# A change to a kernel

A Trainium2 kernel in raw Bass. Each change is traced through the code before it is run; then its result is given, and at the end why.

## The inputs

From the reference program:

~~~python
D_MODEL = 1024
BATCH = 1
SEQ = 256
DEPTH = 4
N_MIXERS = 3
HEAD_DIM = 64
PLE_DIM = 256
D_FF = 4 * D_MODEL
NORM_EPS = 1e-6
NEG_INF = -1e30
Q_BLOCK = 128
REL_BUCKETS = 32
REL_MAX_DIST = 128
REL_HEADS = D_MODEL // HEAD_DIM
DA_HEADS = D_MODEL // (2 * HEAD_DIM)
DA_IN = 3 * D_MODEL
NSA_HEADS = D_MODEL // HEAD_DIM
NSA_KV_GROUPS = 4
NSA_GROUP_SIZE = NSA_HEADS // NSA_KV_GROUPS
NSA_CMP_LEN = 32
NSA_CMP_STRIDE = 16
NSA_CMP_HIDDEN = 256
NSA_SEL_LEN = 64
NSA_TOP_N = 16
NSA_WINDOW = 512
NSA_Q_CHUNK = 64
NSA_FORCE_SCORE = 1e4
NSA_KV_DIM = NSA_KV_GROUPS * HEAD_DIM
NSA_IN = NSA_HEADS * HEAD_DIM + 6 * NSA_KV_DIM + 3 * NSA_HEADS
FOX_HEADS = D_MODEL // HEAD_DIM
FOX_IN = 3 * D_MODEL + FOX_HEADS
N_DA = (DEPTH + 2) // 3
N_NSA = (DEPTH + 1) // 3
N_FOX = DEPTH // 3
DEPTH_2 = 2
D_FF_2 = 2816
SSD_EXPAND = 2
SSD_D_INNER = SSD_EXPAND * D_MODEL
SSD_HEAD_DIM = 64
SSD_HEADS = SSD_D_INNER // SSD_HEAD_DIM
SSD_GROUPS = 4
SSD_HPG = SSD_HEADS // SSD_GROUPS
def setup_inputs(seed=0):
    out = dict(first_inputs(seed))
    for name, value in second_inputs(seed + 1).items():
        if name != "x":
            out[name + "_2"] = value
    return out
def setup_inputs(seed=0):
    import zlib
    import numpy as np
    out = dict(_drawn_inputs(seed))
    spreads = {}
    factors = {'da_subln': 2.905,
     'ln_ffn1_2': 8.0,
     'ln_mix_2': 7.162,
     'conv_b_2': 30.361,
     'd_skip_2': 28.112,
     'ssd_norm_2': 39.371,
     'q_lora_norm_2': 8.0,
     'kv_lora_norm_2': 8.0,
     'q_norm_2': 8.0,
     'k_norm_2': 8.0,
     'ln_ffn2_2': 8.0}
    for name, (base, spread) in spreads.items():
        noise = np.random.default_rng([zlib.crc32(name.encode()), seed]).standard_normal(out[name].shape)
        drawn = base * np.exp(spread * noise) if base else spread * noise
        out[name] = __import__('jax').numpy.asarray(drawn.astype(out[name].dtype))
    for name, factor in factors.items():
        out[name] = (out[name] * factor).astype(out[name].dtype)
    return out
~~~

## The kernel

This version passes the check below. Parts that the changes do not touch are left out, as marked.

~~~python
import math
from contextlib import ExitStack, contextmanager
import numpy as np
import concourse.bass as bass
from concourse import mybir
from concourse.alu_op_type import AluOpType as ALU
F32 = mybir.dt.float32
F32R = mybir.dt.float32r
I32 = mybir.dt.int32
ACT = mybir.ActivationFunctionType
AX = mybir.AxisListType
P = 128
D = 1024
S = 256
NT = S // P
DC = D // P
# ... lines 17 to 28 left out
O_Z, O_XBC, O_DT, O_CQ, O_CKV, O_KR, O_G = 0, 2048, 5120, 5152, 5664, 5920, 5984
# ... lines 30 to 32 left out
        self.eng, self.n, self.per, self.i, self.last = eng, {}, {}, None, None
        self.m = 0
    def adds(self, s, k=1):
        self.n[s] = self.n.get(s, 0) + k
        self.last = s
        return k
    def skip(self, s, k=1):
        self.n[s] = self.n.get(s, 0) + k
    def sofar(self, s, back=0):
        v = self.n.get(s, 0) - back
        if self.i is not None and self.per.get(s, 0):
            return self.i * self.per[s] + v
        return v
    def next(self, s, k=1):
        self.skip(s, k)
        return self.sofar(s)
# ... lines 49 to 64 left out
def shape_constants():
# ... lines 66 to 81 left out
    mask = np.concatenate([np.zeros((P, P), np.float32), tri], axis=1)
# ... lines 83 to 111 left out
def build(nc, d, out, stop=None):
    ctx = ExitStack()
    with ctx:
        sb = lambda n, s, dt=F32: ctx.enter_context(nc.sbuf_tensor(n, s, dt))
        sem = lambda n: ctx.enter_context(nc.semaphore(n))
# ... lines 117 to 120 left out
        yT = sb("yT", [P, DC, S])
        ahl = sb("ahl", [P, DC, 2, S], F32R)
        ah, al = ahl[:, :, 0, :], ahl[:, :, 1, :]
        ar = sb("ar", [P, 14336])
        ar_r = sb("ar_r", [P, 4096], F32R)
        ident = sb("ident", [P, P])
        ones = sb("ones", [P, P])
        cinv = sb("cinv", [P, 32])
        mask = sb("mask", [P, S])
# ... lines 130 to 133 left out
        ps = ctx.enter_context(nc.psum_tensor("ps", [P, 8, 512], F32))
# ... lines 135 to 139 left out
        s_mm = sem("s_mm")
        s_md = sem("s_md")
        s_wd = sem("s_wd")
# ... lines 143 to 157 left out
        s_d = sem("s_d")
        s_u = sem("s_u")
        s_uh = sem("s_uh")
# ... lines 161 to 170 left out
        s_ol = sem("s_ol")
# ... lines 172 to 184 left out
        s_sc = sem("s_sc")
        s_scd = sem("s_scd")
        s_mx = sem("s_mx")
        s_e = sem("s_e")
        s_pt = sem("s_pt")
        s_pc = sem("s_pc")
# ... lines 191 to 240 left out
        s_km = sem("s_km")
# ... lines 242 to 262 left out
        s_cp = sem("s_cp")
        s_ct = sem("s_ct")
        s_cc = sem("s_cc")
        s_cv = sem("s_cv")
        s_vb = sem("s_vb")
# ... lines 268 to 273 stand in the diff
            v = t[:, at:at + n]
            if len(shape) == 2:
                return v
            names = "abcd"[:len(shape) - 1]
            return v.rearrange(f"p ({' '.join(names)}) -> p {' '.join(names)}", **{c: s for c, s in zip(names[1:], shape[2:])})
        qk = view(ar, 0, [P, DC, 2, S])
        vv = view(ar, 4096, [P, NT, D])
        bias = view(ar, 6144, [P, H64, S])
        scb = view(ar, 10240, [P, 2, 2, 384])
        ptb = [view(ar, 11776, [P, 2, 384]), view(ar, 13568, [P, 2, 384])]
        otmp = view(ar, 12544, [P, 2, 2, P])
        orow = yT[:, :, :].rearrange("p c t -> p (c t)").rearrange("p (q n) -> p q n", q=NT)
# ... lines 286 to 294 left out
        bank = lambda b: ps[:, b, :].rearrange("p (g t) -> p g t", g=2)
# ... lines 296 to 300 left out
        def load(E, parts, size, least=P * 8):
# ... lines 302 to 330 left out
        def dve_lo_half(E, part):
# ... lines 332 to 335 left out
            nc.vector.tensor_tensor(wl[:, n, c], raw[:, n, c], wh[:, n, c].bitcast(F32), ALU.subtract).then_inc(done, E.adds(done))
            E.m += part
        def sp_wide(E, w, cols, kc=DC):
# ... lines 339 to 351 left out
        def sp_mlp(E, w1, w2):
            n = w1.shape[1] // S
            strip = lambda u: sp_cols(E, w1[:, S * u:S * u + S], S, DC)
# ... lines 355 to 360 left out
        def sp_glu(E, w13, w2, between=None):
# ... lines 362 to 382 left out
        def dve_lo(E):
            n = E.m
            if n >= len(sizes):
                return
            E.m += 1
            slot = n % NS
            E.eng.wait_ge(s_hi, n + 1)
            nc.vector.tensor_tensor(wl[:, slot, 0:sizes[n]], raw[:, slot, 0:sizes[n]], wh[:, slot, 0:sizes[n]].bitcast(F32), ALU.subtract).then_inc(s_lo, E.adds(s_lo))
        def pe_block(E, cols, kc):
            n = E.m
            E.m += 1
            E.eng.wait_ge(s_lo, n + 1)
            return n, wv(wh, n % NS, cols, kc), wv(wl, n % NS, cols, kc)
        def ends(E, n, last, s):
            last.then_inc(s, E.adds(s))
            read[n] = (s, E.n[s])
        def mm3(o, wa, wb, xa, xb, start, stop):
            nc.tensor.matmul(o, wa, xa, start=start, stop=False)
            nc.tensor.matmul(o, wa, xb, start=False, stop=False)
            return nc.tensor.matmul(o, wb, xa, start=False, stop=stop)
        def pe_T(E, xa, xb, b0, s, cols=S, kc=DC, k0=0, first=True, final=True, width=S, between=None):
            n, a, b = pe_block(E, cols, kc)
            nm = cols // P
# ... lines 406 to 425 left out
        def pe_wide(E, b0, s, between=None, at=DC - 1):
# ... lines 427 to 447 left out
        def pe_pair(E, b0, s, after=None, xa=ah, xb=al, first=True, final=True, s2=None, high=True, highs=DC):
# ... lines 449 to 472 left out
        def pe_rows(E, xa, xb, out, s, cols=512, kcs=(4, 4)):
# ... lines 474 to 490 left out
        def pe_sums(E, pair, pairs, b, at=0):
# ... lines 492 to 521 left out
        def pe_added_sums(E, b, s=s_qv):
# ... lines 523 to 526 left out
        def act_square(E, pair, src, s=s_sq):
# ... lines 528 to 532 left out
        r8, nr2 = view(sm, 252, [P, 2]), view(sm, 254, [P, 2])
# ... lines 534 to 540 left out
        def dve_score_root(E):
            E.eng.wait_ge(s_rt, E.sofar(s_rt))
            nc.vector.tensor_scalar(r8, r2, 0.125, None, ALU.mult).then_inc(s_d, E.adds(s_d))
        def act_normed(E, nch, b, oh, mid=0, hi=0):
# ... lines 545 to 552 left out
        def dve_normed(E, src, gcol, nch, b, oh, ol, mid=0, lo=0):
# ... lines 554 to 557 left out
            def low(c):
                E.eng.wait_ge(s_oh, E.next(s_oh))
                nc.vector.tensor_tensor(ol[:, c, :], tn[:, c, :], oh[:, c, :].bitcast(F32), ALU.subtract).then_inc(s_ol, E.adds(s_ol))
# ... lines 561 to 568 left out
        def act_scaled(E, gcol, squares=True, his=(), chunks=range(DC), freed=False):
            for c in chunks:
# ... lines 571 to 576 left out
                if gcol is None:
                    nc.scalar.activation(ah[:, c, :], xT[:, c, :], ACT.Copy).then_inc(s_oh, E.adds(s_oh))
                else:
                    nc.scalar.activation(ah[:, c, :], xT[:, c, :], ACT.Copy, scale=gcol(c)).then_inc(s_oh, E.adds(s_oh))
                if squares and c % 2:
                    act_square(E, c // 2, xT[:, c - 1:c + 1, :], s_qd)
        def dve_scaled(E, gcol, c):
            E.eng.wait_ge(s_oh, E.next(s_oh))
            if gcol is None:
                nc.vector.tensor_tensor(al[:, c, :], xT[:, c, :], ah[:, c, :].bitcast(F32), ALU.subtract).then_inc(s_ol, E.adds(s_ol))
            else:
                nc.vector.scalar_tensor_tensor(out=al[:, c, :], in0=xT[:, c, :], scalar=gcol(c), in1=ah[:, c, :].bitcast(F32),
                                               op0=ALU.mult, op1=ALU.subtract).then_inc(s_ol, E.adds(s_ol))
        ssq = view(sm, 616, [P, NT, 2])
        def act_rows_post(E, gcol, squares, ahead):
# ... lines 592 to 596 left out
            def square(q, h):
                E.eng.wait_ge(s_mm, E.next(s_mm))
                nc.scalar.activation(sq[:, 4 * q + 2 * h:4 * q + 2 * h + 2, :], bank(4 + 2 * q + h), ACT.Square, accum_out=ssq[:, q, h:h + 1]).then_inc(s_yq, E.adds(s_yq))
            def part(q):
                E.eng.wait_ge(s_yq, E.sofar(s_yq))
                nc.scalar.activation(ssq[:, q, 0:1], ssq[:, q, 0:1], ACT.Identity, scale=1.0 / D, bias=epsc).then_inc(s_yh, E.adds(s_yh))
            def root(q):
                E.eng.wait_ge(s_yh, E.sofar(s_yh))
                E.eng.wait_ge(s_yq, E.sofar(s_yq))
                nc.scalar.activation(std[:, q:q + 1], ssq[:, q, 1:2], ACT.Sqrt, scale=1.0 / D, bias=ssq[:, q, 0:1]).then_inc(s_yd, E.adds(s_yd))
# ... lines 607 to 612 left out
            nc.scalar.activation(orow[:, 1, 0:512], ps[:, 6, :], ACT.Copy, scale=r2[:, 1:2]).then_inc(s_ywa, E.adds(s_ywa))
# ... lines 614 to 619 left out
        def dve_rows_post(E, post, gcol, ahead, squares):
# ... lines 621 to 625 left out
            for q in range(NT):
                E.eng.wait_ge(s_yd, E.next(s_yd))
                nc.vector.reciprocal(r2[:, q:q + 1], std[:, q:q + 1]).then_inc(s_yk, E.adds(s_yk))
# ... lines 629 to 642 left out
        def pe_row_chunks(E, b):
            for c in (2 * b, 2 * b + 1):
                for q in range(NT):
                    o = ps[:, 6 + b % 2, (c % 2) * S + q * P:(c % 2) * S + (q + 1) * P]
                    last = nc.tensor.transpose(o, orow[:, q, c * P:(c + 1) * P], ident[:, :])
            last.then_inc(s_yt, E.adds(s_yt))
        def pe_rows_turned(E):
            E.eng.wait_ge(s_ywa, E.next(s_ywa))
            E.eng.wait_ge(s_ywd, E.next(s_ywd, 3))
            for b in range(2):
                pe_row_chunks(E, b)
# ... lines 654 to 661 stand in the diff
                    if u == 0 and q == 1:
                        E.eng.wait_ge(s_od, E.sofar(s_od))
                        if added is not None:
                            E.eng.wait_ge(s_ca, added)
                    t = slice(q * P, (q + 1) * P)
                    for h in range(2):
                        for k in range(2):
                            w = slice(512 * h, 512 * h + 512)
                            last = mm3(ps[:, 4 + 2 * q + h, :], ah[:, 2 * u + k, t], al[:, 2 * u + k, t], a[:, k, w], b[:, k, w],
# ... lines 671 to 673 left out
                ends(E, blk, last, s_mm if u == 3 else s_wd)
                if u == 0 and late is not None:
                    late()
                if u == 1:
                    pe_p_rows(E)
# ... lines 679 to 681 left out
        def pe_down(E, u, n, s, after=None):
            E.eng.wait_ge(s_hl, E.next(s_hl))
            blk, a, b = pe_block(E, D, 2)
# ... lines 685 to 695 left out
        def pe_down_rows(E, u, n, s, ring=4, glu=False):
# ... lines 697 to 700 left out
            blk, a, b = pe_block(E, D, 2)
# ... lines 702 to 783 left out
        def pe_p_rows(E):
            n, a, b = pe_block(E, S, NT)
            for at, t in enumerate((a, b)):
                for c in range(2):
                    for q in range(NT):
                        last = nc.tensor.transpose(bank(at)[:, c, q * P:(q + 1) * P], t[:, q, c * P:(c + 1) * P].bitcast(F32), ident[:, :])
            ends(E, n, last, s_pt0)
        def pe_embed(E, s, mid=None):
# ... lines 792 to 881 left out
        def pe_glu(E, s_up, final=False, high=True):
# ... lines 883 to 924 left out
        def act_glu(E, final=False):
# ... lines 926 to 986 left out
        def dve_added(E, scale, gcol=None, los=(0, 0, 0, 1), s=s_x, ready=s_md, b0=4):
# ... lines 988 to 999 left out
        v4 = vv.rearrange("p q (j n) -> p q j n", n=P)
        o4 = orow.rearrange("p q (j n) -> p q j n", n=P)
        nm, sums, rs = view(sm, 616, [P, 2, 2, 2]), view(sm, 624, [P, 4, 2, 2]), view(sm, 640, [P, 2, 2, 2])
# ... lines 1003 to 1006 left out
        COLS = ((0, P), (P, 384))
        AHEAD = ((("k", 1),), (("v", 1), ("q", 2)), (("k", 2),), (("v", 2), ("q", 3)), (("k", 3),), (("v", 3),), (), ())
        FIRST = (("q", 0), ("k", 0), ("v", 0), ("q", 1))
        LATER = tuple(s for turn in AHEAD for s in turn)
        def pe_strip(E, kind, b, m, blk, s=s_mm):
            n, wa, wb = blk
            o = ps[:, b, m * S:(m + 1) * S]
            c = slice(m * P, (m + 1) * P)
            for k in range(DC):
                if kind == "v":
                    last = mm3(o, ah[:, k, c], al[:, k, c], wa[:, k, :], wb[:, k, :], m == 0 and k == 0, m == 1 and k == DC - 1)
                else:
                    last = mm3(o, wa[:, k, c], wb[:, k, c], ah[:, k], al[:, k], m == 0 and k == 0, m == 1 and k == DC - 1)
            if m:
                ends(E, n, last, s)
        def act_strip(E, kind, i, b, rooted="k", hi=True):
            if kind in rooted:
                E.skip(s_kd)
            else:
                E.eng.wait_ge(s_mm, E.next(s_mm))
                if kind == "v":
                    for q in range(NT):
                        last = nc.scalar.activation(vv[:, q, S * i:S * i + S], bank(b)[:, q, :], ACT.Copy, scale=r2[:, q:q + 1])
                    last.then_inc(s_ev, E.adds(s_ev))
                else:
                    nc.scalar.activation(qk[:, 2 * i:2 * i + 2, 0, :], bank(b), ACT.Copy).then_inc(s_ev, E.adds(s_ev))
            if hi:
                act_hi(E)
        stb = st[:, :].unsqueeze(1).to_broadcast([P, 2, S])
        def dve_strip(E, kind, i, b):
            E.eng.wait_ge(s_km, E.next(s_km))
            nc.vector.tensor_tensor(qk[:, 2 * i:2 * i + 2, "qk".index(kind), :], bank(b), stb, ALU.mult).then_inc(s_kd, E.adds(s_kd))
        def pe_scores(E, score, j, scd):
            if j >= 2:
                E.eng.wait_ge(s_scd, scd + j - 1)
            for c in range(2):
                for q, (a, b) in enumerate(COLS):
                    mm = score(j, c, slice(q * P, (q + 1) * P), slice(0, b - a), ps[:, 2 * (j % 2) + c, a:b])
            mm.then_inc(s_sc, E.adds(s_sc))
        def evictions(E, rooted):
            evicted, n = {}, {s_ev: E.n.get(s_ev, 0), s_kd: E.n.get(s_kd, 0)}
# ... lines 1048 to 1052 left out
        def pe_attention_strips(E, score, value, wide, evicted, scd, rooted="k", tail=None):
            n, e, pc, od = 8, *(E.n.get(s, 0) for s in (s_e, s_pc, s_od))
            order = FIRST + LATER
            def turn(j):
                E.eng.wait_ge(s_e, e + j + 1)
                if j:
                    E.eng.wait_ge(s_pc, pc + j)
                for c in range(2):
                    for t in range(3):
                        mm = nc.tensor.transpose(ps[:, 4 + c, t * P:(t + 1) * P], scb[:, j % 2, c, t * P:(t + 1) * P], ident[:, :])
                    if c == 0 and j + 2 >= n:
                        mm.then_inc(s_th, E.adds(s_th))
                mm.then_inc(s_pt, E.adds(s_pt))
            def values(j):
                if j + 2 >= n:
                    E.eng.wait_ge(s_ph, E.next(s_ph))
                else:
                    E.eng.wait_ge(s_pc, pc + j + 1)
# ... lines 1071 to 1074 left out
                if j % 2 == 0:
                    E.eng.wait_ge(*evicted["v", j // 2])
                for c in range(2):
                    if c and j + 2 >= n:
                        E.eng.wait_ge(s_pc, pc + j + 1)
# ... lines 1080 to 1082 left out
                    mm = nc.tensor.matmul(o[:, P:P + wide], ptb[j % 2][:, c, 2 * P:], value(j, c, 1), start=False, stop=True)
                mm.then_inc(s_o, E.adds(s_o))
            def begun(s):
                E.eng.wait_ge(*evicted[order[order.index(s) - 1]])
                blk = pe_block(E, S, DC)
# ... lines 1088 to 1091 left out
            for j in range(n):
                if j + 1 < n - 1:
                    if j % 2:
                        E.eng.wait_ge(*evicted["q", (j + 1) // 2])
                        E.eng.wait_ge(*evicted["k", (j + 1) // 2])
                    pe_scores(E, score, j + 1, scd)
                if AHEAD[j]:
                    blk = begun(AHEAD[j][0])
                turn(j)
                if j + 3 == n:
                    pe_scores(E, score, n - 1, scd)
                if j + 2 >= n and tail is not None:
                    tail(j + 2 - n, od)
                if AHEAD[j]:
                    ended(AHEAD[j][0], blk)
                values(j)
                if len(AHEAD[j]) > 1:
                    blk = begun(AHEAD[j][1])
                    ended(AHEAD[j][1], blk)
            for s in (s_e, s_pc, s_od):
                E.skip(s, n)
# ... lines 1113 to 1126 stand in the diff
                    nc.scalar.activation(ptb[j % 2][:, 0, :], ps[:, 4, 0:384], ACT.Copy).then_inc(s_ph, E.adds(s_ph))
                    E.eng.wait_ge(s_pt, E.next(s_pt))
                    nc.scalar.activation(ptb[j % 2][:, 1, :], ps[:, 5, 0:384], ACT.Copy).then_inc(s_pc, E.adds(s_pc))
                    return
                E.eng.wait_ge(s_pt, E.next(s_pt))
                nc.scalar.activation(ptb[j % 2][:, :, :], ps[:, 4:6, 0:384], ACT.Copy).then_inc(s_pc, E.adds(s_pc))
            def square(j):
# ... lines 1134 to 1136 left out
                for q in range(NT):
                    act = nc.scalar.activation(osq[:, j % 2, q, :], o4[:, q, j, :], ACT.Square, accum_out=hs[:, 8 * q + j:8 * q + j + 1])
# ... lines 1139 to 1142 left out
            for j in range(n):
# ... lines 1144 to 1147 left out
                if j + 2 >= n and tail is not None:
                    tail(j + 2 - n)
                if j >= deep and j not in early:
                    probs(j)
                if callable(strips):
                    strips(j)
                else:
                    for kind, i in AHEAD[j]:
                        act_strip(E, kind, i, 7, rooted, hi=j != n - 3)
                if squares and j + 2 == n:
                    probs(n - 1)
# ... lines 1159 to 1161 left out
                    square(j - 1)
                    middle()
            if squares:
                square(n - 2)
# ... lines 1166 to 1188 stand in the diff
                nc.vector.reciprocal(r, sums[:, j % 4]).then_inc(s_d, E.adds(s_d))
                E.eng.wait_ge(s_d, E.sofar(s_d))
                if kind == "da":
                    nc.vector.tensor_scalar(r[:, 1, :], r[:, 1, :], lamn[:, lamL[0]:lamL[0] + 1], None, ALU.mult).then_inc(s_d, E.adds(s_d))
                    E.eng.wait_ge(s_d, E.sofar(s_d))
                if kind == "nsa":
# ... lines 1195 to 1198 left out
                rb = r.unsqueeze(3).to_broadcast([P, 2, NT, wide])
# ... lines 1200 to 1203 left out
                if kind == "da":
                    nc.vector.tensor_tensor(otmp[:, :, :, :], src, rb, ALU.mult).then_inc(s_d, E.adds(s_d))
                    E.eng.wait_ge(s_d, E.sofar(s_d))
                    nc.vector.tensor_tensor(o4[:, :, j, :], otmp[:, 0], otmp[:, 1], ALU.add).then_inc(s_od, E.adds(s_od))
                elif kind == "nsa" and j >= 8:
                    if j > 8:
                        E.eng.wait_ge(s_oa, j - 8)
# ... lines 1211 to 1226 stand in the diff
                    scaled(j + 1)
                if j >= deep and j + 2 < n:
                    scaled(j + 2)
                if j in post:
# ... lines 1231 to 1233 left out
                if callable(strips):
                    strips(j)
                    if j + 1 == deep:
                        scaled(j + 2)
                else:
                    if j + 3 == n:
                        if middle is not None:
                            middle()
                        scaled(n - 1)
                    lows = len(AHEAD[j - 1] if j else FIRST[3:])
                    for _ in range(min(lows, 1) if j + 2 != n else 0):
# ... lines 1245 to 1254 left out
        def pe_scores_heads(keys_of, fox=False):
            def score(j, c, qs, keys, o):
# ... lines 1257 to 1267 left out
        def pe_turn_tail(E):
            def tail(i, od):
                E.eng.wait_ge(s_od, od + 4 + 2 * i)
                for b in ((0, 1), (2,))[i]:
                    pe_turn_bank(E, b, orow)
            def late():
                pe_turn_bank(E, 3, orow)
            return tail, late
        def act_turn(E, scale=1.0, oh=None, banks=range(4)):
            oh = ah if oh is None else oh
            for b in banks:
                E.eng.wait_ge(s_tp, E.next(s_tp))
                for c in (2 * b, 2 * b + 1):
                    sc = scale(c) if callable(scale) else scale
                    last = nc.scalar.activation(oh[:, c, :], bank(b)[:, c % 2, :], ACT.Copy, scale=sc)
                last.then_inc(s_uh, E.adds(s_uh))
        def dve_turn(E, scale=1.0, oh=None, ol=None, banks=range(4)):
            oh, ol = (ah, al) if oh is None else (oh, ol)
            for b in banks:
                E.eng.wait_ge(s_uh, E.next(s_uh))
                for c in (2 * b, 2 * b + 1):
                    sc = scale(c) if callable(scale) else scale
                    last = nc.vector.scalar_tensor_tensor(out=ol[:, c, :], in0=bank(b)[:, c % 2, :], scalar=sc, in1=oh[:, c, :].bitcast(F32),
                                                          op0=ALU.mult, op1=ALU.subtract)
                last.then_inc(s_ol, E.adds(s_ol, 2))
# ... lines 1293 to 1319 left out
        def act_first(E):
            e = E.eng
            e.dma_start(ident[:, :], d["c_ident"]).then_inc(s_in, 16)
# ... lines 1323 to 1327 left out
        def sp_consts(E):
# ... lines 1329 to 1332 left out
            e.dma_start(mask[:, :], d["c_mask"]).then_inc(s_const, 16)
# ... lines 1334 to 1485 left out
        def sp_qkv(E, w, between=None, narrow=None):
# ... lines 1487 to 1497 left out
        def pe_first(E, b, s=s_mm):
            blk = pe_block(E, S, DC)
# ... lines 1500 to 1504 left out
        def pe_value_strip(E, b):
            pe_added_sums(E, 3)
            blk = pe_block(E, S, DC)
# ... lines 1508 to 1510 left out
        def pe_da(E, layer):
            evicted, scd = evictions(E, "k"), E.n.get(s_scd, 0)
            score = pe_scores_heads(lambda j: qk[:, j, 1, :])
# ... lines 1514 to 1523 left out
            if layer == 0:
# ... lines 1525 to 1527 left out
                E.eng.wait_ge(*evicted["q", 0])
                E.eng.wait_ge(*evicted["k", 0])
                pe_scores(E, score, 0, scd)
                E.eng.wait_ge(s_mixa, E.next(s_mixa, 2))
            else:
                blk = pe_block(E, S, DC)
                pe_strip(E, "q", 7, 0, blk)
                E.eng.wait_ge(*evicted["q", 0])
                E.eng.wait_ge(*evicted["k", 0])
# ... lines 1537 to 1567 left out
        def act_subln(E, half):
            E.eng.wait_ge(s_hn, E.sofar(s_hn))
            h = h3[:, :, 4 * half:4 * half + 4]
            nc.scalar.activation(h, h, ACT.Sqrt, scale=1.0 / P, bias=epsc).then_inc(s_mixa, E.adds(s_mixa))
            E.skip(s_mix, 2)
        def dve_subln(E, half):
            E.eng.wait_ge(s_mixa, E.next(s_mixa))
            h = h3[:, :, 4 * half:4 * half + 4]
            nc.vector.reciprocal(h, h).then_inc(s_d, E.adds(s_d))
            E.eng.wait_ge(s_d, E.sofar(s_d))
            E.eng.wait_ge(s_od, E.sofar(s_od))
            for b in (2 * half, 2 * half + 1):
                o, r = o4[:, :, 2 * b:2 * b + 2, :], h3[:, :, 2 * b:2 * b + 2]
                nc.vector.tensor_tensor(o, o, r.unsqueeze(3).to_broadcast([P, NT, 2, P]), ALU.mult).then_inc(s_mix, E.adds(s_mix))
# ... lines 1582 to 1596 left out
        def pe_narrow(E, cols, kc, xa, xb, b, s):
# ... lines 1598 to 1600 left out
            for k in range(kc):
                c = slice(k * cols, k * cols + P)
                last = mm3(ps[:, b, 0:S], wh[:, n % NS, c], wl[:, n % NS, c], xa[:, k], xb[:, k], k == 0, k == kc - 1)
            ends(E, n, last, s)
        def pe_fox(E):
            evicted, scd = evictions(E, "qk"), E.n.get(s_scd, 0)
            score = pe_scores_heads(lambda j: qk[:, j, 1, :], True)
            pe_pair(E, 0, s_km)
            pe_added_sums(E, 3)
            pe_narrow(E, 16, 8, ah, al, 2, s_km)
            pe_spread(E, 3, s_rs)
            pe_first(E, 6)
            E.eng.wait_ge(s_st, E.next(s_st))
            pe_first(E, 7, s_km)
            E.skip(s_mix)
            E.skip(s_mixa)
# ... lines 1617 to 1626 stand in the diff
            nc.scalar.activation(fn[0:H64, :], fn[0:H64, :], ACT.Exp).then_inc(s_a, E.adds(s_a))
            E.eng.wait_ge(E.last, E.sofar(E.last))
            nc.scalar.activation(fn[0:H64, :], fn[0:H64, :], ACT.Ln, bias=1.0).then_inc(s_mixa, E.adds(s_mixa))
        def act_fox(E):
            act_std(E, DC, 3)
            act_strip(E, "q", 0, 0, "qk")
            act_strip(E, "k", 0, 1, "qk")
            E.eng.wait_ge(s_rs, E.next(s_rs))
# ... lines 1635 to 1643 stand in the diff
                E.eng.wait_ge(s_d, E.sofar(s_d))
                nc.vector.tensor_tensor(fpk, fpk, ident[:, at:at + 16:2], ALU.add).then_inc(s_d, E.adds(s_d))
            nc.vector.tensor_scalar(fcl[:, :], mask[:, :], 0.0, None, ALU.mult)
            E.eng.wait_ge(s_d, E.sofar(s_d))
            nc.vector.tensor_copy(fsel[:, :, :], fpk.unsqueeze(2).to_broadcast([P, 8, P])).then_inc(s_d, E.adds(s_d))
# ... lines 1649 to 1651 left out
            h = slice(0, H64)
            dve_strip(E, "q", 0, 0)
            dve_strip(E, "k", 0, 1)
            E.eng.wait_ge(s_km, E.next(s_km))
# ... lines 1656 to 1663 left out
            nc.vector.tensor_tensor(fm[h, :], fm[h, :], fn[h, :], ALU.subtract).then_inc(s_d, E.adds(s_d))
# ... lines 1665 to 1668 left out
            E.eng.wait_ge(E.last, E.sofar(E.last))
            for at in (0, 64):
                nc.vector.tensor_copy(fcl[at:at + H64, :], fc[h, :]).then_inc(s_d, E.adds(s_d))
            E.eng.wait_ge(E.last, E.sofar(E.last))
            for at in (32, 96):
# ... lines 1674 to 1682 stand in the diff
        gat = [view(ar, at, [P, 16, 60]) for at in (10240, 11200)]
        otn = view(ar, 12544, [P, 2, NT, 64])
        gur = [view(ar, 5840, [P, S]), view(ar, 13280, [P, S])]
        gu, gz, ge = (view(ar, 5120 + 240 * k, [P, 2, 2, 60]) for k in range(3))
        pc = qk.rearrange("p (g v) a t -> p g v a t", v=2)[:, :, 0, 1, :].rearrange("p s (h n) -> p s h n", n=32)
# ... lines 1688 to 1692 left out
        yf = yT[:, :, :].rearrange("p c t -> p (c t)")
# ... lines 1694 to 1697 left out
        def sp_nsa(E):
            w = d["nsa_w_in"][0]
            E.eng.wait_ge(s_x, 8)
            strip = lambda at: sp_cols(E, w[:, at:at + S], S, DC)
# ... lines 1702 to 1714 left out
        def pe_nsa(E):
            for name in NSA_EV:
                nsa_ev[name] = E.next(s_ev)
            scd, e, pcs, od = (E.n.get(s, 0) for s in (s_scd, s_e, s_pc, s_od))
            score = pe_scores_heads(lambda j: qk[:, 2 * (j % 8 // 2) + j // 8, 1, :])
            value = lambda j, c, t: (vsel if j < 8 else vwin)[:, t, j % 8, :]
            def evicted(name):
                E.eng.wait_ge(s_ev, nsa_ev[name])
            def hidden(n, b0):
                for h in range(2):
                    blk, a, b = pe_block(E, S, DC)
# ... lines 1726 to 1755 left out
            def turn(j):
                E.eng.wait_ge(s_e, e + j + 1)
                if j:
                    E.eng.wait_ge(s_pc, pcs + j)
                for c in range(2):
                    for t in range(3):
                        mm = nc.tensor.transpose(ps[:, 4 + c, t * P:(t + 1) * P], scb[:, j % 2, c, t * P:(t + 1) * P], ident[:, :])
                mm.then_inc(s_pt, E.adds(s_pt))
            def values(j):
                E.eng.wait_ge(s_pc, pcs + j + 1)
                if j:
                    E.eng.wait_ge(s_od, od + j)
                for c in range(2):
                    o = ps[:, 6, c * S:(c + 1) * S]
                    nc.tensor.matmul(o[:, 0:64], ptb[j % 2][:, c, 0:P], value(j, c, 0), start=True, stop=True)
                    nc.tensor.matmul(o[:, P:P + 64], ptb[j % 2][:, c, P:2 * P], value(j, c, 0), start=True, stop=False)
                    mm = nc.tensor.matmul(o[:, P:P + 64], ptb[j % 2][:, c, 2 * P:], value(j, c, 1), start=False, stop=True)
                mm.then_inc(s_o, E.adds(s_o))
            pe_pair(E, 0, s_km)
            pe_added_sums(E, 3)
            blk = pe_block(E, S, DC)
# ... lines 1777 to 1791 left out
            blk = None
            for j in range(16):
# ... lines 1794 to 1799 left out
                if j in (0, 2, 4, 5):
# ... lines 1801 to 1804 left out
                    blk = pe_block(E, S, DC)
# ... lines 1806 to 1816 left out
                elif j == 6:
                    evicted("kwin")
                    blk = pe_block(E, S, DC)
# ... lines 1820 to 1855 left out
            def late():
# ... lines 1857 to 1967 left out
        def dve_nsa(E):
# ... lines 1969 to 2008 left out
            def added(i):
# ... lines 2010 to 2457 left out
            def low(c):
                E.eng.wait_ge(s_oh, E.next(s_oh))
                nc.vector.tensor_tensor(ol[:, c, :], tn[:, at + c, :], oh[:, c, :].bitcast(F32), ALU.subtract).then_inc(s_ol, E.adds(s_ol))
# ... lines 2461 to 2633 left out
        def pe_mla(E, layer):
# ... lines 2635 to 2699 left out
            def scores(j):
                if j >= 2:
                    E.eng.wait_ge(s_scd, scd + j - 1)
                for product in (score_nope, score_rope):
                    for q, (a, b) in enumerate(COLS):
                        for c in range(2):
                            mm = product(j, c, q, a, b)
                mm.then_inc(s_sc, E.adds(s_sc))
            def turn(j):
                E.eng.wait_ge(s_e, e + j + 1)
                for c in range(2):
                    for t in range(3):
                        mm = nc.tensor.transpose(ps[:, 4 + c, t * P:(t + 1) * P], scb[:, j % 2, c, t * P:(t + 1) * P], ident[:, :])
                mm.then_inc(s_pt, E.adds(s_pt))
            def values(j):
                E.eng.wait_ge(s_pc, pc + j + 1)
                if j:
                    E.eng.wait_ge(s_od, od + j)
                for c in range(2):
                    o = ps[:, 6, c * S:(c + 1) * S]
                    nc.tensor.matmul(o[:, 0:P], ptb[0][:, c, 0:P], vm[:, 0, j, c, :], start=True, stop=True)
                    nc.tensor.matmul(o[:, P:S], ptb[0][:, c, P:2 * P], vm[:, 0, j, c, :], start=True, stop=False)
                    mm = nc.tensor.matmul(o[:, P:S], ptb[0][:, c, 2 * P:], vm[:, 1, j, c, :], start=False, stop=True)
                mm.then_inc(s_o, E.adds(s_o))
# ... lines 2724 to 2743 left out
            def banks(m):
# ... lines 2745 to 2764 left out
        def act_mla(E, layer, gcol):
# ... lines 2766 to 2825 left out
            def probs():
                E.eng.wait_ge(s_pt, E.next(s_pt))
                nc.scalar.activation(ptb[0][:, :, :], ps[:, 4:6, 0:384], ACT.Copy).then_inc(s_pc, E.adds(s_pc))
# ... lines 2829 to 2920 left out
        def dve_mla(E, layer, gcol):
# ... lines 2922 to 2951 left out
            def scaled(j):
                E.eng.wait_ge(s_sc, E.next(s_sc))
                for c in range(2):
                    for q, (a, b) in enumerate(COLS):
                        k = 8 * q + 2 * j + c
                        op = nc.vector.scalar_tensor_tensor(out=scb[:, j % 2, c, a:b], in0=ps[:, 2 * (j % 2) + c, a:b], scalar=rq[:, k:k + 1], in1=mask[:, S - (b - a):],
                                                            op0=ALU.mult, op1=ALU.add)
                op.then_inc(s_scd, E.adds(s_scd))
                E.eng.wait_ge(s_scd, E.sofar(s_scd))
                for q, (a, b) in enumerate(COLS):
                    op = nc.vector.tensor_reduce(nm[:, j % 2, :, q], scb[:, j % 2, :, a:b], AX.X, ALU.max, negate=True)
                op.then_inc(s_mx, E.adds(s_mx))
            def out(j):
                r = rs[:, j % 2]
                E.eng.wait_ge(s_e, E.next(s_e))
                nc.vector.reciprocal(r, sums[:, j % 3]).then_inc(s_d, E.adds(s_d))
                E.eng.wait_ge(s_d, E.sofar(s_d))
                E.eng.wait_ge(s_o, E.next(s_o))
                src = ps[:, 6, :].rearrange("p (c q n) -> p c q n", c=2, q=NT)
                dst = orow.rearrange("p q (j c n) -> p c q j n", c=2, n=P)[:, :, :, j, :]
                nc.vector.tensor_tensor(dst, src, r.unsqueeze(3).to_broadcast([P, 2, NT, P]), ALU.mult).then_inc(s_od, E.adds(s_od))
            def turned(b):
                E.eng.wait_ge(s_uh, E.next(s_uh))
                for c in (2 * b, 2 * b + 1):
                    nc.vector.tensor_tensor(al[:, c, :], bank(b)[:, c % 2, :], ah[:, c, :].bitcast(F32), ALU.subtract).then_inc(s_ol, E.adds(s_ol))
# ... lines 2977 to 2994 left out
            def low(c):
                E.eng.wait_ge(s_oh, E.next(s_oh))
                nc.vector.tensor_tensor(bl[:, c, :], mg[:, c, :], bh[:, c, :].bitcast(F32), ALU.subtract).then_inc(s_ol, E.adds(s_ol))
# ... lines 2998 to 3052 left out
        def _(eng):
# ... lines 3054 to 3068 left out
        def _(eng):
# ... lines 3070 to 3076 left out
            for _ in range(2 * DEPTH2):
                pool_added(E, 4)
        @block.tensor
        def _(eng):
            E = Track(eng)
            pe_start(E)
            for layer in range(DEPTH):
                if layer % 3 == 0:
                    late = pe_da(E, layer)
# ... lines 3086 to 3093 stand in the diff
                pe_second(E, layer)
            if E.m != len(sizes):
                raise ValueError(f"{E.m} blocks used, {len(sizes)} loaded")
        @block.scalar
        def _(eng):
# ... lines 3099 to 3101 left out
            for layer in range(DEPTH):
                if layer % 3 == 0:
                    act_da(E, layer)
                    act_subln(E, 1)
                    act_turn(E, lambda c: subl[:, layer // 3:layer // 3 + 1], banks=(2, 3))
                    act_hi(E)
                elif layer == 1:
# ... lines 3109 to 3120 left out
        def _(eng):
# ... lines 3122 to 3176 left out
~~~

## The check

Each version is built for the chip and then run in the instruction-level simulator with its race detector on. The run must end, and the outputs must be finite and agree with the reference within bounds. A version can fail by a data race, a semaphore race, a deadlock, NaN or inf, wrong values, a read of memory that it has not written, or a refusal by the build. The simulator fills memory that was never written with NaN and refuses most reads of bytes that still belong to an earlier tile.

## Change 1, to the kernel above

~~~diff
--- before.py
+++ after.py
@@ -268,6 +268,9 @@
         s_ca = sem("s_ca")
         s_vz = sem("s_vz")
         s_stl = sem("s_stl")
+        s_pn = sem("s_pn")
+        s_fo = sem("s_fo")
+        s_fe = sem("s_fe")
         scratch = nc.dram_tensor("bias_rows", [H64, 512], F32, kind="Internal").ap()
         def view(t, at, shape):
             n = math.prod(shape[1:])
@@ -654,8 +657,17 @@
         def pe_rows_later(E, k):
             if k in (1, 3):
                 pe_row_chunks(E, 2 + k // 2)
-        def pe_outs(E, late, added=None):
-            for u in range(4):
+        def pe_out_rows(E, blk, u, q):
+            n, a, b = blk
+            t = slice(q * P, (q + 1) * P)
+            for h in range(2):
+                for k in range(2):
+                    w = slice(512 * h, 512 * h + 512)
+                    last = mm3(ps[:, 4 + 2 * q + h, :], ah[:, 2 * u + k, t], al[:, 2 * u + k, t], a[:, k, w], b[:, k, w],
+                               u == 0 and k == 0, u == 3 and k == 1)
+            return last
+        def pe_outs(E, late, added=None, us=range(4)):
+            for u in us:
                 E.eng.wait_ge(s_ol, E.next(s_ol, 2))
                 blk, a, b = pe_block(E, D, 2)
                 for q in range(NT):
@@ -1113,14 +1125,16 @@
             E.skip(s_scd, n)
             for strip in order:
                 E.skip(evicted[strip][0])
+        def act_exps(E, j):
+            E.eng.wait_ge(s_mx, E.next(s_mx))
+            for c in range(2):
+                for q, (a, b) in enumerate(COLS):
+                    x = scb[:, j % 2, c, a:b]
+                    act = nc.scalar.activation(x, x, ACT.Exp, bias=nm[:, j % 2, c, q:q + 1], accum_out=sums[:, j % 4, c, q:q + 1])
+            act.then_inc(s_e, E.adds(s_e))
         def act_attention(E, n, squares=False, strips=None, rooted="k", deep=16, tail=None, middle=None, first=None, early=()):
             def exps(j):
-                E.eng.wait_ge(s_mx, E.next(s_mx))
-                for c in range(2):
-                    for q, (a, b) in enumerate(COLS):
-                        x = scb[:, j % 2, c, a:b]
-                        act = nc.scalar.activation(x, x, ACT.Exp, bias=nm[:, j % 2, c, q:q + 1], accum_out=sums[:, j % 4, c, q:q + 1])
-                act.then_inc(s_e, E.adds(s_e))
+                act_exps(E, j)
             def probs(j):
                 if strips is None and j + 2 >= n:
                     E.eng.wait_ge(s_th, E.next(s_th))
@@ -1166,23 +1180,25 @@
                 square(n - 1)
             else:
                 E.skip(s_od, n)
+        def dve_scaled_scores(E, j, pt, kind, table):
+            E.eng.wait_ge(s_sc, E.next(s_sc))
+            if j >= 2:
+                E.eng.wait_ge(s_pt, pt + j - 1)
+            for q, (a, b) in enumerate(COLS):
+                w = b - a
+                scale = 0.125 if kind == "fox" else r8[:, q:q + 1]
+                tab = bias[:, 2 * (j % 8):2 * (j % 8) + 2, S - w:] if table else mask[:, S - w:].unsqueeze(1).to_broadcast([P, 2, w])
+                op = nc.vector.scalar_tensor_tensor(out=scb[:, j % 2, :, a:b], in0=ps[:, 2 * (j % 2):2 * (j % 2) + 2, a:b], scalar=scale, in1=tab,
+                                                    op0=ALU.mult, op1=ALU.add)
+            op.then_inc(s_scd, E.adds(s_scd))
+            E.eng.wait_ge(s_scd, E.sofar(s_scd))
+            for q, (a, b) in enumerate(COLS):
+                op = nc.vector.tensor_reduce(nm[:, j % 2, :, q], scb[:, j % 2, :, a:b], AX.X, ALU.max, negate=True)
+            op.then_inc(s_mx, E.adds(s_mx))
         def dve_attention(E, n, kind, table, wide=64, strips=None, deep=16, tail=None, middle=None, ahead=(), post={}):
             pt = E.n.get(s_pt, 0)
             def scaled(j):
-                E.eng.wait_ge(s_sc, E.next(s_sc))
-                if j >= 2:
-                    E.eng.wait_ge(s_pt, pt + j - 1)
-                for q, (a, b) in enumerate(COLS):
-                    w = b - a
-                    scale = 0.125 if kind == "fox" else r8[:, q:q + 1]
-                    tab = bias[:, 2 * (j % 8):2 * (j % 8) + 2, S - w:] if table else mask[:, S - w:].unsqueeze(1).to_broadcast([P, 2, w])
-                    op = nc.vector.scalar_tensor_tensor(out=scb[:, j % 2, :, a:b], in0=ps[:, 2 * (j % 2):2 * (j % 2) + 2, a:b], scalar=scale, in1=tab,
-                                                        op0=ALU.mult, op1=ALU.add)
-                op.then_inc(s_scd, E.adds(s_scd))
-                E.eng.wait_ge(s_scd, E.sofar(s_scd))
-                for q, (a, b) in enumerate(COLS):
-                    op = nc.vector.tensor_reduce(nm[:, j % 2, :, q], scb[:, j % 2, :, a:b], AX.X, ALU.max, negate=True)
-                op.then_inc(s_mx, E.adds(s_mx))
+                dve_scaled_scores(E, j, pt, kind, table)
             def out(j):
                 r = rs[:, j % 2]
                 E.eng.wait_ge(s_e, E.next(s_e))
@@ -1211,16 +1227,10 @@
                     nc.vector.tensor_tensor(otn, src, rb, ALU.mult).then_inc(s_od, E.adds(s_od))
                 else:
                     nc.vector.tensor_tensor(dst, src, rb, ALU.mult).then_inc(s_od, E.adds(s_od))
-            if kind == "fox":
-                dve_strip(E, "q", 1, 7)
             scaled(0)
             if strips is None:
                 dve_lo(E)
             for j in range(n):
-                if kind == "fox" and j:
-                    for of, i in AHEAD[j - 1]:
-                        if of == "q":
-                            dve_strip(E, of, i, 7)
                 if j in ahead:
                     out(j - 1)
                 if j < deep and j + 1 < n and (strips is not None or j + 2 < n):
@@ -1617,10 +1627,73 @@
             E.eng.wait_ge(*evicted["q", 0])
             E.eng.wait_ge(*evicted["k", 0])
             E.eng.wait_ge(s_go, E.next(s_go))
-            tail, late = pe_turn_tail(E)
             pe_scores(E, score, 0, scd)
-            pe_attention_strips(E, score, lambda j, c, t: v4[:, t, j, 64 * c:64 * c + 64], 64, evicted, scd, "qk", tail)
-            return late
+            pe_fox_attention(E, score, evicted, scd)
+        def pe_fox_attention(E, score, evicted, scd):
+            order, pc = FIRST + LATER, E.n.get(s_pc, 0)
+            def turn(j):
+                E.eng.wait_ge(s_pn, j + 1)
+                if j:
+                    E.eng.wait_ge(s_pc, pc + j)
+                for c in range(2):
+                    for t in range(3):
+                        mm = nc.tensor.transpose(ps[:, FTURN[j] + c, t * P:(t + 1) * P], scb[:, j % 2, c, t * P:(t + 1) * P], ident[:, :])
+                mm.then_inc(s_pt, E.adds(s_pt))
+            def values(j):
+                E.eng.wait_ge(s_pc, pc + j + 1)
+                if j >= 6:
+                    E.eng.wait_ge(s_scd, scd + 8)
+                elif j:
+                    E.eng.wait_ge(s_fe, j)
+                if j % 2 == 0:
+                    E.eng.wait_ge(*evicted["v", j // 2])
+                o = ps[:, FOUT[j], 0:S]
+                for c in range(2):
+                    h = slice(64 * c, 64 * c + 64)
+                    nc.tensor.matmul(o[h, :], v4[:, 0, j, h], ptb[j % 2][:, c, 0:S], start=True, stop=False, skip_group_check=True)
+                for c in range(2):
+                    h = slice(64 * c, 64 * c + 64)
+                    mm = nc.tensor.matmul(o[h, P:S], v4[:, 1, j, h], ptb[j % 2][:, c, S:], start=False, stop=True, skip_group_check=True)
+                mm.then_inc(s_fo, E.adds(s_fo))
+            def strip(s, m, blk=None):
+                if m == 0:
+                    E.eng.wait_ge(*evicted[order[order.index(s) - 1]])
+                    blk = pe_block(E, S, DC)
+                pe_strip(E, s[0], 7, m, blk, s_km if s[0] in "qk" else s_mm)
+                return blk
+            for j in range(6):
+                if j % 2:
+                    E.eng.wait_ge(*evicted["q", (j + 1) // 2])
+                    E.eng.wait_ge(*evicted["k", (j + 1) // 2])
+                pe_scores(E, score, j + 1, scd)
+                blk = strip(AHEAD[j][0], 0)
+                turn(j)
+                if j == 5:
+                    pe_scores(E, score, 7, scd)
+                strip(AHEAD[j][0], 1, blk)
+                values(j)
+                for s in AHEAD[j][1:]:
+                    strip(s, 1, strip(s, 0))
+            turn(6)
+            E.eng.wait_ge(s_ol, E.next(s_ol, 2))
+            E.eng.wait_ge(s_fe, 6)
+            E.eng.wait_ge(*evicted["v", 3])
+            blk0 = pe_block(E, D, 2)
+            pe_out_rows(E, blk0, 0, 1)
+            values(6)
+            E.eng.wait_ge(s_ol, E.next(s_ol, 2))
+            blk1 = pe_block(E, D, 2)
+            pe_out_rows(E, blk1, 1, 1)
+            turn(7)
+            ends(E, blk0[0], pe_out_rows(E, blk0, 0, 0), s_wd)
+            values(7)
+            ends(E, blk1[0], pe_out_rows(E, blk1, 1, 0), s_wd)
+            pe_p_rows(E)
+            for s in (s_e, s_pc, s_scd):
+                E.skip(s, 8)
+            for s in order:
+                E.skip(evicted[s][0])
+        FTURN, FOUT = (4,) * 7 + (0,), (6,) * 6 + (2, 3)
         def act_forget(E):
             act_hi(E)
             E.eng.wait_ge(s_mix, E.next(s_mix))
@@ -1635,9 +1708,38 @@
             act_forget(E)
             act_strip(E, "v", 0, 6, "qk")
             act_strip(E, "q", 1, 7, "qk")
-            act_attention(E, 8, False, None, "qk", tail=lambda i: act_turn(E, banks=(i,)))
-            act_turn(E, banks=(2, 3))
+            def probs(j):
+                E.eng.wait_ge(s_pt, E.next(s_pt))
+                nc.scalar.activation(ptb[j % 2][:, :, :], ps[:, FTURN[j]:FTURN[j] + 2, 0:384], ACT.Copy).then_inc(s_pc, E.adds(s_pc))
+            def out(j):
+                E.eng.wait_ge(s_fo, E.next(s_fo))
+                o = ps[:, FOUT[j], 0:S]
+                if j < 6:
+                    nc.scalar.activation(yT[:, j, :], o, ACT.Copy).then_inc(s_fe, E.adds(s_fe))
+                else:
+                    nc.scalar.activation(ah[:, j, :], o, ACT.Copy).then_inc(s_uh, E.adds(s_uh))
+            def rounded(b):
+                E.eng.wait_ge(s_fe, 2 * b + 2)
+                nc.scalar.activation(ah[:, 2 * b:2 * b + 2, :], yT[:, 2 * b:2 * b + 2, :], ACT.Copy).then_inc(s_uh, E.adds(s_uh))
+            act_exps(E, 0)
+            for j in range(6):
+                probs(j)
+                act_exps(E, j + 1)
+                if j == 5:
+                    E.eng.wait_ge(s_mm, E.sofar(s_mm) + 1)
+                    rounded(0)
+                for n, (kind, i) in enumerate(AHEAD[j]):
+                    act_strip(E, kind, i, 7, "qk", hi=j != 5)
+                    if n == 0:
+                        out(j)
+            probs(6)
+            rounded(1)
+            act_exps(E, 7)
+            rounded(2)
+            out(6)
             act_hi(E)
+            probs(7)
+            out(7)
         def dve_fox(E):
             nc.vector.tensor_tensor(fpk, ident[:, 0:16:2], ident[:, 32:48:2], ALU.add).then_inc(s_d, E.adds(s_d))
             for at in (65, 97):
@@ -1674,9 +1776,51 @@
                 last = nc.vector.tensor_tensor(fcl[at:at + H64, :], fc[h, :], fcl[h, :].bitcast(F32), ALU.subtract)
             last.then_inc(s_go, E.adds(s_go))
             dve_lo(E)
-            dve_attention(E, 8, "fox", False, 64, tail=lambda: dve_turn(E, banks=(0, 1)))
-            dve_turn(E, banks=(2, 3))
+            pt = E.n.get(s_pt, 0)
+            def scaled(j):
+                dve_scaled_scores(E, j, pt, "fox", False)
+            def normalised(j):
+                r, x = rs[:, j % 2], scb[:, j % 2]
+                E.eng.wait_ge(s_e, E.next(s_e))
+                nc.vector.reciprocal(r, sums[:, j % 4]).then_inc(s_d, E.adds(s_d))
+                E.eng.wait_ge(s_d, E.sofar(s_d))
+                for q, (a, b) in enumerate(COLS):
+                    op = nc.vector.tensor_tensor(x[:, :, a:b], x[:, :, a:b], r[:, :, q:q + 1].to_broadcast([P, 2, b - a]), ALU.mult)
+                op.then_inc(s_pn, E.adds(s_pn))
+            def low(c, n):
+                E.eng.wait_ge(s_uh, E.next(s_uh))
+                x = yT[:, c:c + 2, :] if n == 2 else bank(FOUT[c])[:, 0:1, :]
+                nc.vector.tensor_tensor(al[:, c:c + n, :], x, ah[:, c:c + n, :].bitcast(F32), ALU.subtract).then_inc(s_ol, E.adds(s_ol, n))
+            dve_strip(E, "q", 1, 7)
+            scaled(0)
             dve_lo(E)
+            for j in range(6):
+                if j:
+                    for of, i in AHEAD[j - 1]:
+                        if of == "q":
+                            dve_strip(E, of, i, 7)
+                    normalised(j)
+                scaled(j + 1)
+                if j == 0:
+                    normalised(0)
+                if j == 5:
+                    scaled(7)
+                    normalised(6)
+                    low(0, 2)
+                lows = len(AHEAD[j - 1] if j else FIRST[3:])
+                dve_lo(E)
+                for of, i in AHEAD[j]:
+                    if of == "k":
+                        dve_strip(E, of, i, 7)
+                for _ in range(lows - 1):
+                    dve_lo(E)
+            low(2, 2)
+            normalised(7)
+            low(4, 2)
+            low(6, 1)
+            dve_lo(E)
+            low(7, 1)
+            E.skip(s_pt, 8)
         qn = lambda c: qk[:, c, 0, :]
         vsel = view(ar, 4096, [P, NT, DC, 64])
         vwin = view(ar, 5120, [P, NT, DC, 64])
@@ -3086,8 +3230,11 @@
                 elif layer == 1:
                     late = pe_nsa(E)
                 else:
-                    late = pe_fox(E)
-                pe_outs(E, late, 4 if layer == 1 else None)
+                    pe_fox(E)
+                if layer == 2:
+                    pe_outs(E, None, us=(2, 3))
+                else:
+                    pe_outs(E, late, 4 if layer == 1 else None)
                 pe_mlp(E)
                 pe_ple(E)
             for layer in range(DEPTH2):
~~~

### Trace

1. The hunks, in order.
- Three new semaphores: `s_pn`, `s_fo`, `s_fe`.
- `pe_out_rows` is new (banks `4 + 2*q + h`); `pe_outs` gains `us`.
- `act_exps` and `dve_scaled_scores` are lifted out with unchanged text.
- `dve_attention` loses its fox `dve_strip` calls.
- `pe_fox_attention` is new: transposes into `FTURN[j]`, `FTURN[j]+1` (4,5 for j=0..6; 0,1 for j=7), value matmuls into `FOUT[j]` (6 for j=0..5, then 2 and 3), strips in bank 7, output blocks u=0,1.
- `act_fox` gets `probs`, `out`, `rounded`, writing `ptb`, `yT`, `ah`.
- `dve_fox` gets `normalised` (`scb` in place) and `low` (`al`).
- Layer 2 calls `pe_outs(E, None, us=(2, 3))`.

2. Are the value matmuls sound in PSUM? `o[h, :]` for c=0 covers partitions 0-63 and for c=1 partitions 64-127. The Trainium skill, "PSUM — Partial Sum Buffer", says a first matmul clears the written-bits only on the quadrants it writes. The two `start=True` therefore leave each other alone. Columns 0:128 take key block 0 for query block 0. Columns 128:256 take key block 0 and then add `ptb[..., S:]`, shape [128,128], which matches `o[h, P:S]`. Both operands are fp32 from partition 0. Whether the builder takes the `skip_group_check` keyword is not decided by any printed line.

3. Do the counts agree? `s_pt`: PE adds 8, ACT `probs` takes 8, DVE skips 8. `s_uh`: `rounded(0..2)`, `out(6)`, `out(7)` give 5, against `low` called 5 times. `s_ol`: DVE adds 2+2+2+1+1 = 8, and PE takes 2+2 in the attention and 2+2 in `pe_outs`. ACT blocks: the old code had `act_hi` for j=0..4 plus one final; the new code has the same. DVE: the loop gives 1+1+2+1+2+1 = 8 `dve_lo`, plus one before and one after. `s_pn`, `s_fo` and `s_fe` are used in layer 2 only, so absolute values hold. The counts match.

4. Bank 6, trips j=0..5. `values(j)` waits `s_fe >= j`, which `out(j-1)` gives after reading bank 6. `values(0)` waits `evicted["v", 0]`, the read of bank 6 by `act_strip(E, "v", 0, 6, ...)`. `out(j)` waits `s_fo`. Both directions are ordered.

5. Banks 4,5. `turn(j)` waits `s_pc >= pc + j`, the copy of turn j-1. `turn(7)` writes banks 0,1 and waits `s_pn >= 8`. On DVE, `scaled(6)` waited on its own `s_scd` long before `normalised(7)`, so the reads of banks 0,1 are done. `pe_out_rows(blk0, 0, 0)` writes banks 4,5 after `values(6)` waited `s_pc >= pc + 7`, which covers `probs(6)`.

6. Banks 6,7 for q=1 are guarded by `s_fe >= 6` and `evicted["v", 3]`. Banks 2,3 in `values(6)` and `values(7)` are guarded by `s_scd >= scd + 8`, the end of the scaling of score 7. `pe_scores(7)` waits `scd + 6`, the scaling of score 5. These lines close all three.

7. `scb` slots. `scaled(j+1)` waits `s_pt >= pt + j`, so turn j-1 has read slot (j+1)%2. At j=5, `scaled(7)` waits `pt + 6` (turn 5), and PE issues `turn(5)` then `pe_scores(7)`. `normalised(j)` waits `s_e`, and `turn(j)` waits `s_pn >= j + 1`. `sums` slot j%4 is rewritten by exps j+4, which is far behind the reciprocal. No gap appears.

8. Can `ah` and `al` be overwritten while strips still read them? `rounded(0)` is preceded by `wait_ge(s_mm, sofar + 1)`, the end of strip ("v",3), the last reader. `low(0, 2)` waits `s_uh` from `rounded(0)`. Later writes come after those waits on the same queues. `rounded(b)` waits `s_fe >= 2b + 2` for `yT`. Ordered.

9. Deadlock at j=5? `rounded(0)` needs strip ("v",3) half 1. PE reaches it after `turn(5)` (needs `normalised(5)`, `probs(4)`) and `pe_scores(7)` (needs `scaled(5)`). DVE passes those before `low(0, 2)`. `act_exps(6)` needs `scaled(6)`, which needs score 6 and turn 4, both issued earlier. `turn(6)` needs `normalised(6)`, which comes before `low(0, 2)`, and needs `act_exps(6)`, which comes before `rounded(0)`. `dve_lo` at j=5 serves a block whose `act_hi` ran at j=4. In the tail, `blk1` needs `s_ol` +4 from `low(2, 2)`, and `turn(7)` needs `normalised(7)` after `act_exps(7)`. No cycle shows. The slot count `NS` and `load` are left out, so holding `blk0` and `blk1` together is not traced.

10. Banks 2,3 after the attention. `low(6, 1)` and `low(7, 1)` read them after `s_uh`, so never together with ACT's `out`. PE later waits `s_ol` +8 at u=3. At u=2 it waits +6, which covers `low(4, 2)` only, and it reads chunks 4,5. That wait is enough.

11. `pe_p_rows` now follows `values(7)`. It does `pe_block`, then `nc.tensor.transpose(bank(at)...)` for at = 0, 1, so it writes banks 0 and 1. The last reader of those banks is ACT's `probs(7)`, `ps[:, 0:2, 0:384]`. Is that read ordered before the write? `values(7)` waits `s_pc >= pc + 8`, which `probs(7)` increments. `pe_p_rows` is issued after that wait on PE. Closed by that line.

12. Removed waits in `pe_outs`. The `u == 0 and q == 1` branch waited `s_od` for the old reader of bank 6, and step 6 shows its replacement. PE no longer skips `s_od`. DVE's `out` is gone for fox, so `s_od` gains nothing on either engine. ACT: the old `act_attention` ended with `E.skip(s_od, n)`, and the new `act_fox` has no skip, so all three stay level for layer 3. `s_o`, `s_th`, `s_ph` and `s_tp` lose both their increments and waits. PE's old `E.skip(s_scd, n)` and strip skips are repeated. `ends(..., s_wd)` for u=0,1 matches the old count.

13. Values. The probabilities are normalised per query row before the transpose: `r[:, :, q:q+1]` has index (c, q), matching `sums[:, j % 4, c, q]`. Chunk j holds heads 2j and 2j+1 on partitions 0-63 and 64-127, the layout the old turn gave. `mm3` starts at u=0, k=0 per bank and stops at u=3, k=1. `yT` aliases `orow`; its earlier readers belong to the previous layer and its later writes follow `s_mm` at u=3, after all `low` reads.

14. No step found a fault. The riskiest new access is the write to banks 0,1 by `turn(7)` and then `pe_p_rows`, closed by `s_pn >= 8` and `s_pc >= pc + 8`. What stays open is the block ring with two held blocks and the keyword in step 2, both decided in lines left out. The forecast is a pass.

Verdict before the run: it passes the check (chance of passing: 77 in 100).

### Result

The version passed the check. It also gave the right result on a Trainium2 chip.

## Why change 1 passed

A near version failed with a data race:

~~~text
PsumBankConflict: PSUM bank conflict (core 0): PE WRITE(ps) and the earlier DVE READ(ps) both use PSUM bank 2, partitions 0-31, and nothing orders them: the earlier instruction is DVE instruction #770 and engine PE is only synchronized with DVE instructions through #768.
Prior Instruction I-26191 : DVE TensorTensor wait:S[s_uh]>=14 out=[dt.float32r@ahl_set+3328:[[4096, 128], [1, 256]]] in=[dt.float32@ps_set+1024:[[4096, 128], [1, 256]], dt.float32@ahl_set+3072:[[4096, 128], [1, 256]]] op=AluOpType.subtract  update:S[s_ol]++1
[cut]
~~~

From that version to this one:

~~~diff
--- before.py
+++ after.py
@@ -1644,9 +1644,9 @@
                 if j >= 6:
                     E.eng.wait_ge(s_scd, scd + 8)
-                elif j >= 2:
-                    E.eng.wait_ge(s_fe, j - 1)
+                elif j:
+                    E.eng.wait_ge(s_fe, j)
                 if j % 2 == 0:
                     E.eng.wait_ge(*evicted["v", j // 2])
-                o = bank(FOUT[j])[:, j % 2, :]
+                o = ps[:, FOUT[j], 0:S]
                 for c in range(2):
                     h = slice(64 * c, 64 * c + 64)
@@ -1694,5 +1694,5 @@
             for s in order:
                 E.skip(evicted[s][0])
-        FTURN, FOUT = (4,) * 7 + (0,), (6,) * 6 + (2,) * 2
+        FTURN, FOUT = (4,) * 7 + (0,), (6,) * 6 + (2, 3)
         def act_forget(E):
             act_hi(E)
@@ -1714,5 +1714,5 @@
             def out(j):
                 E.eng.wait_ge(s_fo, E.next(s_fo))
-                o = bank(FOUT[j])[:, j % 2, :]
+                o = ps[:, FOUT[j], 0:S]
                 if j < 6:
                     nc.scalar.activation(yT[:, j, :], o, ACT.Copy).then_inc(s_fe, E.adds(s_fe))
@@ -1790,5 +1790,5 @@
             def low(c, n):
                 E.eng.wait_ge(s_uh, E.next(s_uh))
-                x = yT[:, c:c + 2, :] if n == 2 else bank(FOUT[c])[:, c % 2:c % 2 + 1, :]
+                x = yT[:, c:c + 2, :] if n == 2 else bank(FOUT[c])[:, 0:1, :]
                 nc.vector.tensor_tensor(al[:, c:c + n, :], x, ah[:, c:c + n, :].bitcast(F32), ALU.subtract).then_inc(s_ol, E.adds(s_ol, n))
             dve_strip(E, "q", 1, 7)
~~~

The weak point is the tail, where PE's `values(7)` can run alongside DVE's `low(6, 1)`. `values(7)` waits only `s_pc >= pc + 8` and `s_scd >= scd + 8`. PE's last direct wait on DVE before it is `s_pn >= 8` in `turn(7)`, given by `normalised(7)`, which DVE issues before `low(4, 2)` and `low(6, 1)`. Nothing orders the pair, so `FOUT = (6,) * 6 + (2, 3)` separates them by bank: `low(6, 1)` reads bank 2, `values(7)` writes bank 3. Bank 3's previous reader, `scaled(7)`, is covered by `scd + 8`.

The near version had `(2,) * 2`, with head pairs 6 and 7 in the two halves of bank 2. Its message names DVE reading `ps_set+1024` (bank 2, 2 × 512) and writing `ahl_set+3328` (6 × 512 + 256, `al` chunk 6), which is `low(6, 1)`. The PE write is `values(7)`: between `values(6)` and the `s_ol` wait at u=3 that covers `low(6, 1)`, it is the only PE write into bank 2, and #768 fits the end of `normalised(7)`, two instructions before #770.

The rule is in the Trainium skill, "PSUM — Partial Sum Buffer", and the message agrees: two engines on one bank and quadrant collide even at disjoint columns. The near version on a chip: not run. With bank 6 reused at columns `0:S`, `wait_ge(s_fe, j)` puts `values(j)` after `out(j-1)`.

The trace in hindsight. Steps 4 to 8 and 11 carried the pass by closing the bank and buffer reuses that they examined. The pair that the near version broke, `values(7)` against `low(6, 1)`, went unchecked: step 6 tested banks 2 and 3 only against the score scaling, and step 14 named banks 0,1 as riskiest.

Step 10 is false in "never together with ACT's `out`": `low(6, 1)` waits only the `s_uh` of `out(6)` and can overlap `out(7)`, which reads bank 3, not bank 2.

The block counts in steps 3 and 9 and the semaphore list in step 12 rested partly on left-out lines. The result settles both open doubts: the builder takes `skip_group_check`, and holding `blk0` and `blk1` together does not deadlock.

To carry over. When a change gives consecutive matmul outputs new PSUM places, check each matmul against every ScalarE or VectorE read of the previous output that can still be running. A different column range of the same bank and quadrant needs a semaphore, or another bank or quadrant.
